# A change to a kernel

A Trainium2 kernel in Tile for eight cores. Each change is traced through the code before it is run; then its result is given, and at the end why.

## The inputs

From the reference program:

~~~python
D_MODEL = 1024
BATCH = 1
SEQ = 256
DEPTH = 2
D_PLE = 256
D_POOL = 512
D_CONV = D_MODEL - D_POOL
POOL_WINDOWS = (2, 4, 8, 16)
N_POOL_GROUPS = len(POOL_WINDOWS)
POOL_GROUP_DIM = D_POOL // N_POOL_GROUPS
CONV_WIDTH = 31
D_IN_PROJ = D_POOL + 2 * D_CONV
D_FF_DENSE = 2816
N_EXPERTS = 8
TOP_K = 2
D_FF_EXPERT = 3584
N_DENSE = (DEPTH + 1) // 2
N_MOE = DEPTH // 2
DEEPNORM_ALPHA = (2.0 * DEPTH) ** 0.25
DEEPNORM_BETA = (8.0 * DEPTH) ** -0.25
LN_EPS = 1e-5
kernel_name = "hybrid_pool_conformer_moe_deepnorm"
_drawn_inputs = setup_float32
def setup_float32(seed: int = 0) -> dict:
    key = jax.random.key(0)
    ks = iter(jax.random.split(key, 32))
    f32 = jnp.float32
    def nrm(shape, scale):
        return jax.random.normal(next(ks), shape, f32) * scale
    def gain(shape):
        return 1.0 + nrm(shape, 0.02)
    L = DEPTH
    return {
        "x": nrm((BATCH, SEQ, D_MODEL), 1.0),
        "p": nrm((DEPTH, BATCH, SEQ, D_PLE), 1.0),
        "w_in": nrm((L, D_MODEL, D_IN_PROJ), D_MODEL ** -0.5),
        "pool_w": nrm((L, N_POOL_GROUPS, POOL_GROUP_DIM, POOL_GROUP_DIM), POOL_GROUP_DIM ** -0.5),
        "pool_scale": gain((L, D_POOL)),
        "conv_w": nrm((L, CONV_WIDTH, D_CONV), CONV_WIDTH ** -0.5),
        "conv_b": nrm((L, D_CONV), 0.02),
        "conv_ln_g": gain((L, D_CONV)),
        "conv_ln_b": nrm((L, D_CONV), 0.02),
        "conv_pw": nrm((L, D_CONV, D_CONV), D_CONV ** -0.5),
        "w_out": nrm((L, D_MODEL, D_MODEL), DEEPNORM_BETA * D_MODEL ** -0.5),
        "ln1_g": gain((L, D_MODEL)),
        "ln1_b": nrm((L, D_MODEL), 0.02),
        "dense_w1": nrm((N_DENSE, D_MODEL, D_FF_DENSE), D_MODEL ** -0.5),
        "dense_w3": nrm((N_DENSE, D_MODEL, D_FF_DENSE), D_MODEL ** -0.5),
        "dense_w2": nrm((N_DENSE, D_FF_DENSE, D_MODEL), DEEPNORM_BETA * D_FF_DENSE ** -0.5),
        "router_w": nrm((N_MOE, D_MODEL, N_EXPERTS), D_MODEL ** -0.5),
        "exp_w1": nrm((N_MOE, N_EXPERTS, D_MODEL, D_FF_EXPERT), D_MODEL ** -0.5),
        "exp_w3": nrm((N_MOE, N_EXPERTS, D_MODEL, D_FF_EXPERT), D_MODEL ** -0.5),
        "exp_w2": nrm((N_MOE, N_EXPERTS, D_FF_EXPERT, D_MODEL), DEEPNORM_BETA * D_FF_EXPERT ** -0.5),
        "ln2_g": gain((L, D_MODEL)),
        "ln2_b": nrm((L, D_MODEL), 0.02),
        "ple_gate_w": nrm((L, D_MODEL, D_MODEL), D_MODEL ** -0.5),
        "ple_w": nrm((L, D_PLE, D_MODEL), DEEPNORM_BETA * D_PLE ** -0.5),
    }
def setup_float32(seed=0):
    import zlib
    import numpy as np
    out = dict(_drawn_inputs(seed))
    spreads = {}
    factors = {'pool_scale': 7.327, 'conv_b': 5.899, 'conv_ln_g': 7.109, 'conv_ln_b': 8.0}
    for name, (base, spread) in spreads.items():
        noise = np.random.default_rng([zlib.crc32(name.encode()), seed]).standard_normal(out[name].shape)
        drawn = base * np.exp(spread * noise) if base else spread * noise
        out[name] = __import__('jax').numpy.asarray(drawn.astype(out[name].dtype))
    for name, factor in factors.items():
        out[name] = (out[name] * factor).astype(out[name].dtype)
    return out
def setup_inputs():
    return {k: jnp.asarray(v).astype(jnp.bfloat16) for k, v in setup_float32(0).items()}
~~~

## The kernel

This version passes the check below. Parts that the changes do not touch are left out, as marked.

~~~python
import numpy as np
import ml_dtypes
from concourse import mybir
import concourse.bass as bass
ACT = mybir.ActivationFunctionType
OP = mybir.AluOpType
BF = mybir.dt.bfloat16
F32 = mybir.dt.float32
F32R = mybir.dt.float32r
AX = mybir.AxisListType
ALPHA = 4.0 ** 0.25
EPS = 1e-5
G = [list(range(8))]
def input_shard_spec():
    c = ("core_a", "core_b", "hbm")
    return {
        "pool_w": (None, ("core_a", "core_b"), None, "hbm"),
        "pool_scale": (None, c),
        "conv_w": (None, None, c),
        "conv_b": (None, c),
        "dense_w1": (None, None, c),
        "dense_w3": (None, None, c),
# ... lines 23 to 43 left out
def kernel(tc, ins, outs):
# ... lines 45 to 47 left out
    band_d = nc.inline_tensor(band_np, name="c_band")
    pid = nc.sync.partition_id()
    pidv = nc.vector.partition_id()
    chain = []
    gates = []
    DEPTH = 5
    SY = mybir.DependencyInfo(mybir.DependencyClass.Sync, mybir.DependencyReason.DATA)
    def load(out, in_):
        d = nc.sync.dma_start(out=out, in_=in_)
        chain.append(d)
        return d
    def wload(out, in_):
        d = nc.sync.dma_start(out=out, in_=in_)
        if len(chain) >= DEPTH:
            tc.add_manual_dep(d.ins, chain[-DEPTH].ins.name, SY, reason="pace")
        while gates:
            tc.add_manual_dep(d.ins, gates.pop().ins.name, SY, reason="gate")
        chain.append(d)
        return d
    from contextlib import ExitStack
    with ExitStack() as es:
# ... lines 69 to 74 left out
        pp = es.enter_context(tc.psum_pool(name="ps", bufs=4))
# ... lines 76 to 80 left out
        x_nat = xp.tile([128, 2, 1024], BF, name="x_nat", tag="X")
        xv = ins["x"][0].rearrange("(b p) c -> p b c", p=128)
        misc = cp.tile([128, 520], BF, name="misc")
# ... lines 84 to 91 left out
        def load_vg(i, f, halves=(0, 1)):
            if 0 in halves:
                win[i] = wp.tile([128, 8, 128], BF, name="win_vg", tag="win_vg")
            src = ins["w_in"][i].rearrange("(k p) c -> p k c", p=128)
            for q in halves:
                f(win[i][:, :, 64 * q : 64 * q + 64], src[:, :, bass.ds(pid * 64 + 512 * (q + 1), 64)])
        def load_wpl(i, f):
            src = ins["w_in"][i].rearrange("(k p) c -> p k c", p=128)
            wpl = wp.tile([128, 8, 128], BF, name="win_p", tag="win_p")
            f(wpl[:], src[:, :, bass.ds((pid // 2) * 128, 128)])
            winp[i] = wpl
        load_vg(0, load)
        load_wpl(0, load)
        cw = cp.tile([31, 2, 64], BF, name="cw")
        nc.scalar.dma_start(out=cw[:], in_=ins["conv_w"].rearrange("i k c -> k i c"))
        band = cp.tile([128, 2, 256], BF, name="band")
        load(band[:], band_d[bass.ds(pid // 2, 1), :, :, :].rearrange("o p b t -> p (o b) t"))
        GBO = cp.tile([2, 2, 128], BF, name="GBO")
        for q, n in enumerate(("ln2_g", "ln2_b")):
            nc.sync.dma_start(out=GBO[q : q + 1], in_=ins[n][:, bass.ds(pid * 128, 128)].unsqueeze(0))
        vecB = cp.tile([36, 128], BF, name="vecB")
        nc.gpsimd.memset(vecB[:], 0.0)
# ... lines 114 to 117 left out
        vecA = cp.tile([64, 128], BF, name="vecA")
        for j, n in enumerate(("ln1_g", "ln1_b", "ln2_g", "ln2_b")):
            nc.gpsimd.dma_start(out=vecA[16 * j : 16 * j + 16, :], in_=ins[n].rearrange("i (k c) -> (i k) c", c=128))
        p_nat = cp.tile([128, 2, 2, 256], BF, name="p_nat")
        nc.gpsimd.dma_start(out=p_nat[:], in_=ins["p"][:, 0].rearrange("i (b t) c -> t i b c", t=128))
        rw8 = cp.tile([8, 128, 8], BF, name="rw8")
        nc.gpsimd.dma_start(out=rw8[:], in_=ins["router_w"][0].rearrange("(k p) e -> k p e", p=128))
        plw, WM, WC = [None] * 2, [None] * 2, [None] * 2
        def load_mix(i, rest=True):
            t = a2.tile([128, 64], BF, name="plw", tag="plw")
            wload(t[:], ins["pool_w"][i, 0])
            plw[i] = t
            t = wp.tile([128, 8, 1024], BF, name="WM", tag="WM")
            srcw = ins["w_out"][i, 0:512].rearrange("(r p) c -> p r c", p=64)
            for h in range(2):
                wload(t[0:64, 4 * h : 4 * h + 4], srcw[:, 4 * h : 4 * h + 4])
            WM[i] = t
            if rest:
                load_cpw(i)
            WC[i] = wp.tile([128, 4, 1024], BF, name="WC", tag="WC")
        def load_cpw(i):
            wload(WM[i][64:128, :, 0:512], ins["conv_pw"][i].rearrange("(r p) c -> p r c", p=64))
        def load_wc(i, h):
            srcw = ins["w_out"][i, 512:1024].rearrange("(k p) c -> p k c", p=128)
            wload(WC[i][:, 2 * h : 2 * h + 2], srcw[:, 2 * h : 2 * h + 2])
        load_mix(0)
        DN = wp.tile([128, 8704], BF, name="DN", tag="DN")
# ... lines 145 to 147 left out
        def load_dense():
            wload(dw1, ins["dense_w1"][0].rearrange("(k p) c -> p k c", p=128))
            wload(dw3, ins["dense_w3"][0].rearrange("(k p) c -> p k c", p=128))
        def load_dw2a():
            wload(dw2[:, 0:2, :], ins["dense_w2"][0, 0:256].rearrange("(k p) c -> p k c", p=128))
        def load_dw2b():
            wload(dw2[0:96, 2, :], ins["dense_w2"][0, 256:352])
        ple_w = [None] * 2
        def load_ple(i):
            g = wp.tile([128, 8, 128], BF, name="gw", tag="gw")
            w = wp.tile([128, 2, 128], BF, name="pw", tag="pw")
            wload(g[:], ins["ple_gate_w"][i].rearrange("(k p) c -> p k c", p=128)[:, :, bass.ds(pid * 128, 128)])
            wload(w[:], ins["ple_w"][i].rearrange("(k p) c -> p k c", p=128)[:, :, bass.ds(pid * 128, 128)])
            ple_w[i] = g, w
        ew = []
        pieces = [(c, j, q) for c in range(14) for j in range(3) for q in range(2)]
        def load_pieces(n):
            for _ in range(int(2 * n)):
                c, j, q = pieces.pop(0)
                if j == 0 and q == 0:
                    ew.append((
                        ep.tile([128, 8, 256], BF, name="ew1", tag="ew1"),
                        ep.tile([128, 8, 256], BF, name="ew3", tag="ew3"),
                        ep.tile([128, 2, 1024], BF, name="ew2", tag="ew2"),
                    ))
                t = ew[c][j]
                if j < 2:
                    src = ins[("exp_w1", "exp_w3")[j]][0, 0, :, c * 256 : (c + 1) * 256].rearrange("(k p) f -> p k f", p=128)
                    wload(t[:, 4 * q : 4 * q + 4], src[:, 4 * q : 4 * q + 4])
                else:
                    r = c * 256 + q * 128
                    wload(t[:, q], ins["exp_w2"][0, 0, r : r + 128, :])
        onesb = cp.tile([128, 128], BF, name="onesb")
        nc.vector.memset(onesb[:], 1.0)
        ones512 = cp.tile([128, 128], BF, name="ones512")
        nc.vector.memset(ones512[:], 1.0 / 512)
        ones1024 = cp.tile([128, 128], BF, name="ones1024")
        nc.vector.memset(ones1024[:], 1.0 / 1024)
        po = [[acc_p.tile([128, 512], F32, name=f"po{jb}{q}") for q in range(2)] for jb in range(2)]
        def warm(n, rhs=None):
            for _ in range(n):
                if rhs is None:
                    nc.tensor.matmul(
                        po[0][0][:].rearrange("p (a f) -> p a f", a=4), onesb[:], onesb[:].unsqueeze(1).to_broadcast([128, 4, 128]),
                        start=True, stop=True,
                    )
                else:
                    nc.tensor.matmul(
                        po[0][0][:].rearrange("p (a f) -> p a f", a=2), onesb[:], rhs.unsqueeze(1).to_broadcast([128, 2, 256]),
                        start=True, stop=True,
                    )
        warm(6)
        sls = []
        for q in range(3):
            t = cp.tile([128, 256], F32, name=f"esl{q}")
            nc.gpsimd.memset(t[:], 0.0)
            sls.append(t)
        I2 = cp.tile([128, 64], BF, name="I2")
        nc.vector.tensor_add(I2[:], ident[:, 0:64], ident[:, 64:128])
        wT = cp.tile([128, 2, 16], BF, name="wT")
        nc.vector.memset(wT[:], 0.0)
        D = []
        def build_D(i, eng):
            d = cp.tile([128, 16, 64], BF, name=f"D{i}")
            eng.tensor_tensor(
                d[:],
                I2[:].unsqueeze(1).to_broadcast([128, 16, 64]),
                wT[:, i, :].unsqueeze(2).to_broadcast([128, 16, 64]),
                OP.mult,
            )
            D.append(d)
        X = xp.tile([128, 8, 256], BF, name="X0", tag="X")
        for q in range(4):
            pt = pp.tile([128, 2, 256], BF, name="pt", tag="mm")
# ... lines 222 to 225 left out
            if q % 2 == 0:
                nc.vector.tensor_copy(X[:, 2 * q : 2 * q + 2, :], pt[:])
            else:
                nc.scalar.copy(X[:, 2 * q : 2 * q + 2, :], pt[:])
        pt = pp.tile([64, 2, 32], BF, name="ptc", tag="mm")
# ... lines 231 to 235 left out
        VA = cp.tile([128, 64], F32, name="VA")
        VB = cp.tile([128, 36], F32, name="VB")
        VAb = cp.tile([128, 64], BF, name="VAb")
        m01 = cp.tile([128, 2], F32, name="m01")
        pT = []
        rwf = cp.tile([128, 8, 8], F32, name="rwf")
        RW = cp.tile([1, 3, 11], F32, name="RW")
        def params_b():
            pt = pp.tile([128, 36], BF, name="ptv", tag="mm")
            nc.tensor.transpose(pt[:], vecB[:], ident[0:36, 0:36])
            nc.vector.tensor_copy(VB[:], pt[:])
        def params_a():
            pt = pp.tile([128, 64], BF, name="ptv", tag="mm")
            nc.tensor.transpose(pt[:], vecA[:], ident[0:64, 0:64])
            nc.vector.tensor_copy(VA[:], pt[:])
            nc.vector.tensor_copy(VAb[:], pt[:])
            nc.vector.tensor_copy(m01[:], ident[:, 0:2])
            params_p()
            own_tokens(X, xf0)
            load_wc(0, 0)
            load_wc(0, 1)
            load_dense()
            load_dw2b()
        def params_p():
            build_D(1, nc.gpsimd)
            for i in range(2):
                pt = pp.tile([128, 2, 256], BF, name="ptp", tag="mm")
                for k in range(2):
                    for b in range(2):
                        nc.tensor.transpose(pt[:, k, b * 128 : (b + 1) * 128], p_nat[:, i, b, k * 128 : (k + 1) * 128], ident)
                t = cp.tile([128, 2, 256], BF, name=f"pT{i}")
                nc.vector.tensor_scalar(t[:], pt[:], 0.5, None, OP.mult)
                pT.append(t)
        def params_r():
            pt = pp.tile([128, 8, 8], BF, name="ptr", tag="mm")
            for e in range(8):
                nc.tensor.transpose(pt[:, e, :], rw8[:, :, e], ident[0:8, 0:8])
            nc.vector.tensor_copy(rwf[:].rearrange("p k e -> p e k"), pt[:])
            for q in range(2):
                nc.vector.memset(po[1][q][:], 0.0)
        cgbs = []
        def params_c():
            cgb = pp.tile([1, 2, 8], F32, name="cgb", tag="mm")
            for q in range(2):
                for k in range(8):
                    c = 8 + 16 * q + k
                    nc.tensor.matmul(cgb[:, q, :], VA[:, c : c + 1], rwf[:, k, :], start=(q == 0 and k == 0), stop=(q == 1 and k == 7), skip_group_check=True)
            cgbs.append(cgb)
        def params_d():
            cgb = cgbs[0]
            nc.vector.memset(RW[:], 0.0)
            for q in range(3):
                nc.vector.memset(RW[:, q, 8 + q : 9 + q], 1.0)
            nc.vector.tensor_copy(RW[:, 0:2, 0:8], cgb[:])
            nc.vector.tensor_mul(rwf[:], rwf[:], VA[:, 8:16].unsqueeze(2).to_broadcast([128, 8, 8]))
        def coll(out, in_, **kw):
            with tc.collective(replica_groups=G, shared_outs=[out], sems=1) as cc:
                (recv,) = cc.sems
                inc = cc.remote_dma_broadcast_einops(out, in_, remote_sem=recv, **kw)
                cc.wait_inc(recv, inc, acquire=[out])
        def coll_tok(out, in_):
            with tc.collective(replica_groups=G, shared_outs=[out], sems=1) as cc:
                (recv,) = cc.sems
                inc = 0
                for b in range(2):
                    inc += cc.remote_dma_broadcast_einops(
                        out[:, b], in_[16 * b : 16 * b + 16], remote_sem=recv, repeat="R j f -> S (R j) f"
                    )
                cc.wait_inc(recv, inc, acquire=[out])
        def own_tokens(X, dst):
            v = X[:].rearrange("p k (b r j) -> p k b r j", b=2, r=8)
            dv = dst[:].rearrange("p k (b j) -> p k b j", b=2)
            for b in range(2):
                nc.vector.tensor_copy(dv[:, :, b, :], v[:, :, b, bass.ds(pidv, 1), :].rearrange("p k o j -> p k (o j)"))
        def ln_tail(sl, z, T, g, b, outs_):
            n_ = sl.stop - sl.start
            bt = lambda a: a.unsqueeze(1).to_broadcast([n_, 8, 32])
            bc = lambda a: a.unsqueeze(2).to_broadcast([n_, 8, 32])
            mm = ap.tile([128, 32], F32, name="mm", tag="mm")[sl]
            nc.vector.tensor_copy(mm, T[:, 0, :])
            ve = ap.tile([128, 32], F32, name="ve", tag="ve")[sl]
# ... lines 317 to 319 left out
            sd = ap.tile([128, 32], F32, name="sd", tag="sd")[sl]
            nc.scalar.activation(sd, ve, ACT.Sqrt)
            nc.scalar.preload_act_table(ACT.Silu)
            nz = ap.tile([128, 8, 32], F32, name="nz", tag="nz")[sl]
            nc.vector.tensor_sub(nz, z, bt(mm))
            nc.vector.tensor_mul(nz, nz, bc(g))
            rs = ap.tile([128, 32], F32, name="rs", tag="rs")[sl]
            nc.vector.reciprocal(rs, sd)
            nc.vector.tensor_mul(nz, nz, bt(rs))
            return [nc.vector.tensor_add(o, nz, bc(b)) for o in outs_][0]
        bt = lambda a: a.unsqueeze(1).to_broadcast([128, 8, 32])
        bc = lambda a: a.unsqueeze(2).to_broadcast([128, 8, 32])
        def resid_z(xf, pm, jn, i):
            c0 = jn * 32 + i * 8
            zb = ap.tile([128, 8, 32], BF, name="zb", tag="zb")
            nc.vector.scalar_tensor_tensor(zb[:], xf, ALPHA, pm, OP.mult, OP.add)
            sq = ap.tile([128, 8, 32], BF, name="sq", tag="sq")
            nc.scalar.activation(sq[:], zb[:], ACT.Square)
            z = ap.tile([128, 8, 32], F32, name="z", tag="z")
            nc.vector.scalar_tensor_tensor(z[:], xf, ALPHA, pm, OP.mult, OP.add)
            zg = a2.tile([128, 8, 32], BF, name="zgb", tag="xb")
            zi = nc.vector.tensor_mul(zg[:], z[:], bc(VA[:, c0 : c0 + 8]))
            T = pp.tile([128, 2, 32], F32, name="T", tag="mm")
            for r in range(8):
# ... lines 344 to 346 left out
            ST = a2.tile([128, 48], F32, name="ST", tag="ST")
            nm = ap.tile([128, 32], F32, name="nm", tag="mm")
            nc.vector.tensor_scalar(nm[:], T[:, 0, :], -1.0, None, OP.mult)
            ve = ap.tile([128, 32], F32, name="ve", tag="ve")
            nc.vector.tensor_mul(ve[:], nm[:], nm[:])
            nc.vector.scalar_tensor_tensor(ve[:], T[:, 1, :], EPS, ve[:], OP.add, OP.subtract)
            nc.vector.tensor_scalar(ve[:], ve[:], EPS, None, OP.max)
            sd = ap.tile([128, 32], F32, name="sd", tag="sd")
            nc.scalar.activation(sd[:], ve[:], ACT.Sqrt)
            nc.scalar.preload_act_table(ACT.Silu)
            cb0 = ap.tile([128, 32], F32, name="cb0", tag="cb0")
            nc.vector.tensor_scalar(cb0[:], nm[:], m01[:, 0:1], None, OP.mult)
            nc.vector.reciprocal(ST[:, 0:32], sd[:])
            si = nc.vector.scalar_tensor_tensor(ST[:, 32:48].bitcast(BF), sd[:], m01[:, 1:2], cb0[:], OP.mult, OP.add)
            return z, zg, ST, nm, zi, si
        def coll2(o1, i1, o2, i2):
            with tc.collective(replica_groups=G, shared_outs=[o1, o2], sems=2) as cc:
                s1, s2 = cc.sems
                n1 = cc.remote_dma_broadcast_einops(o1, i1, remote_sem=s1, repeat="R p f -> S p R f")
                n2 = cc.remote_dma_broadcast_einops(o2, i2, remote_sem=s2, repeat="R p f -> S p R f")
                cc.wait_inc(s1, n1, acquire=[o1])
                cc.wait_inc(s2, n2, acquire=[o2])
        def send_z(zg, ST, name):
            Z = xp.tile([128, 8, 8, 32], BF, name=name, tag="X")
            S = ap.tile([128, 8, 48], F32, name="STr", tag="STr")
            coll2(Z[:].rearrange("p r k t -> p r (k t)"), zg[:].rearrange("p k t -> p (k t)"), S[:], ST[:])
            return Z, S
        def gb_rows(dst, w, c0, n):
            pr_ = pp.tile([2, n], F32, name="gbr", tag="mm")
            for k in range(8):
                nc.tensor.matmul(pr_[:], VAb[:, c0 + k : c0 + k + 17 : 16], w[:, k, :], start=(k == 0), stop=(k == 7))
            nc.vector.tensor_copy(dst, pr_[:])
        def mixer(i, xk, n4, xo, post, post2):
            pvg = pp.tile([128, 256], F32, name="pvg", tag="mm")
            for k in range(8):
                nc.tensor.matmul(n4(pvg[:]), win[i][:, k, :], xk(k), start=(k == 0), stop=(k == 7))
            sg = ap.tile([64, 256], F32, name="sg", tag="sg")
            nc.scalar.activation(sg[:], pvg[64:128, :], ACT.Tanh, scale=0.5)
            V2 = ap.tile([128, 288], BF, name="V2", tag="V2")
# ... lines 386 to 390 left out
            pu = pp.tile([128, 256], F32, name="pu", tag="mm")
            for k in range(8):
                nc.tensor.matmul(n4(pu[:]), winp[i][:, k, :], xk(k), start=(k == 0), stop=(k == 7))
            u = ap.tile([128, 256], BF, name="u", tag="u")
            nc.scalar.copy(u[:], pu[:])
            py = pp.tile([64, 256], F32, name="py", tag="mm")
            for k in range(8):
                nc.tensor.matmul(py[:], D[i][:, k, :], V2[:, 2 * k : 2 * k + 256], start=(k == 0), stop=False)
            post()
            pd = pp.tile([128, 2, 64], F32, name="pd", tag="mm")
            for b in range(2):
                nc.tensor.matmul(pd[:, b, :], u[:, b * 128 : (b + 1) * 128], plw[i][:], start=(b == 0), stop=(b == 1), skip_group_check=True)
            for k in range(8, 16):
                nc.tensor.matmul(py[:], D[i][:, k, :], V2[:, 2 * k : 2 * k + 256], start=False, stop=(k == 15))
            d = ap.tile([128, 2, 64], BF, name="d", tag="d")
            nc.vector.tensor_copy(d[:], pd[:])
            ym = ap.tile([128, 8, 32], BF, name="ym", tag="ym")
            perm = lambda a: a.rearrange("p s (b j) -> p b s j", b=2)
            nat = lambda a: a.rearrange("p (b s j) -> p b s j", b=2, s=8)
            nc.scalar.activation(perm(ym[64:128]), nat(py[:]), ACT.Identity, bias=VB[0:64, 32 + i : 33 + i])
            nc.scalar.preload_act_table(ACT.Sqrt)
            ppo = pp.tile([64, 256], F32, name="ppo", tag="mm")
            for b in range(2):
                nc.tensor.matmul(ppo[:], d[:, b, :], band[:, b, :], start=(b == 0), stop=(b == 1))
            gates.append(nc.vector.tensor_scalar(perm(ym[0:64]), nat(ppo[:]), VB[0:64, 34 + i : 35 + i], None, OP.mult))
            YA = a2.tile([128, 8, 32], BF, name="YA", tag="YA")
            coll(YA[:], ym[:], rearrange="R p S t -> S p R t")
            post2()
            warm(4, ym[:].rearrange("p s t -> p (s t)"))
            yc = YA[64:128]
            sq = ap.tile([128, 8, 32], BF, name="sqc", tag="sq")
            nc.scalar.activation(sq[64:128], yc, ACT.Square)
            T = pp.tile([128, 2, 32], F32, name="Tc", tag="mm")
            for r in range(8):
                nc.tensor.matmul(T[:, 0, :], ones512[64:128], YA[64:128, r, :], start=(r == 0), stop=False, skip_group_check=True)
            for r in range(8):
                nc.tensor.matmul(T[:, 1, :], ones512[64:128], sq[64:128, r, :], start=False, stop=(r == 7), skip_group_check=True)
            pm = pp.tile([128, 8, 32], F32, name="pm", tag="mm")
            for m in range(8):
                for r in range(8):
                    nc.tensor.matmul(
                        pm[:, m, :], WM[i][0:64, r, m * 128 : (m + 1) * 128], YA[0:64, r, :],
                        start=(m == 0 and r == 0), stop=False, skip_group_check=True,
                    )
            warm(8)
            sn = ap.tile([128, 8, 32], F32, name="sn", tag="sn")
            ln_tail(slice(64, 128), yc, T[64:128], VB[64:128, i * 8 : i * 8 + 8], VB[64:128, 16 + i * 8 : 24 + i * 8], [sn[64:128]])
            s = ap.tile([128, 8, 32], BF, name="s", tag="s")
            nc.scalar.activation(s[64:128], sn[64:128], ACT.Silu)
            nc.scalar.preload_act_table(ACT.Sqrt)
            pc = pp.tile([128, 4, 32], F32, name="pc", tag="mm")
            for m in range(4):
                for r in range(8):
# ... lines 444 to 447 left out
            yv = ap.tile([128, 4, 32], BF, name="yv", tag="yv")
            nc.vector.tensor_copy(yv[:], pc[:])
            for m in range(8):
                for k in range(4):
# ... lines 452 to 454 left out
                    )
            warm(2)
            return pm
        def reduce_scatter(pf_bf, mid):
            rc = xp.tile([128, 8, 256], BF, name="rc", tag="X")
            nc.scalar.preload_act_table(ACT.Sqrt)
            coll(rc[:], pf_bf[:], rearrange="R p S t -> S p R t")
            mid()
            warm(4, pf_bf[:, 0])
            ps = pp.tile([128, 256], F32, name="rs_ps", tag="mm")
            for r in range(8):
                nc.tensor.matmul(ps[:], ident, rc[:, r, :], start=(r == 0), stop=(r == 7))
            return ps[:].rearrange("p (m t) -> p m t", m=8)
        xf0 = ap.tile([128, 8, 32], F32, name="xo", tag="xo")
# ... lines 469 to 478 left out
        load_wc(1, 1)
        load_pieces(0.5)
        X1, S1 = send_z(zg1, ST1, "X1")
        x1 = ap.tile([128, 8, 32], F32, name="xn", tag="xn")
        nc.vector.tensor_add(x1[:], z1[:], bt(nm1[:]))
        nc.vector.tensor_mul(x1[:], x1[:], bc(VA[:, 0:8]))
        nc.vector.tensor_mul(x1[:], x1[:], bt(ST1[:, 0:32]))
        nc.vector.tensor_add(x1[:], x1[:], bc(VA[:, 16:24]))
        pqs = []
        wg2 = cp.tile([2, 2, 128], BF, name="wg2")
        def ple_pre(i):
            pq = pp.tile([128, 256], F32, name="pq", tag="mm")
            for k in range(2):
                nc.tensor.matmul(pq[:], ple_w[i][1][:, k, :], pT[i][:, k, :], start=(k == 0), stop=(k == 1))
            t = ap.tile([128, 256], F32, name="pqs", tag="pqs")
            nc.vector.tensor_copy(t[:], pq[:])
            pqs.append(t)
            gb_rows(wg2[:, i, :], ple_w[i][0], 32 + i * 8, 128)
        MM = (128, 128, 96)
        rowc = pp.tile([128, 6, 2], F32, name="rowc", tag="mm")
        def rows(j):
            for m in range(3):
                for k in range(8):
                    nc.tensor.matmul(
                        rowc[0 : MM[m], 2 * m + j, :], (dw1, dw3)[j][:, k, m * 128 : m * 128 + MM[m]], VAb[:, k : k + 17 : 16],
                        start=(j == 0 and m == 0 and k == 0), stop=(j == 1 and m == 2 and k == 7), skip_group_check=True,
                    )
        rows(0)
        warm(4)
        rowb = cp.tile([128, 6, 2], BF, name="rowb")
        wr = cp.tile([2, 6, 128], BF, name="wr")
        h = ap.tile([128, 3, 256], BF, name="h", tag="hd")
        r8 = lambda a: a.rearrange("p (r t) -> p r t", r=8)
        h13s = []
        def d_up(m, mid=None):
            mm = MM[m]
            h13 = pp.tile([128, 2, 256], F32, name="h13", tag="mm")
            for j, w in enumerate((dw1, dw3)):
                for k in range(8):
                    nc.tensor.matmul(
                        r8(h13[0:mm, j, :]), w[:, k, m * 128 : m * 128 + mm], X1[:, :, k, :],
                        start=(j == 0 and k == 0), stop=False, skip_group_check=True,
                    )
                if j == 0 and mid:
                    mid()
            h13s.append(h13)
        def d_fix(m):
# ... lines 526 to 532 left out
            a1 = ap.tile([128, 256], F32, name="a1", tag=("P", "Pg")[m % 2])
            nc.vector.tensor_mul(r8(a1[0:mm]), r8(h13s[m][0:mm, 0, :]), rsx)
            sl = a2.tile([128, 256], F32, name="sl", tag="sl")
            nc.scalar.activation(sl[0:mm], a1[0:mm], ACT.Silu)
            a3 = ap.tile([128, 256], F32, name="a3", tag=("Sm", "t2")[m % 2])
            nc.vector.tensor_mul(r8(a3[0:mm]), r8(h13s[m][0:mm, 1, :]), rsx)
            return sl, a3
        def d_h(m, sl, a3):
            nc.vector.tensor_mul(h[0 : MM[m], m, :], sl[0 : MM[m]], a3[0 : MM[m]])
# ... lines 542 to 546 left out
        ptw = pp.tile([2, 6, 128], BF, name="ptw", tag="mm")
        def row_t():
            for q in range(6):
                nc.tensor.transpose(ptw[:, q, 0 : MM[q // 2]], rowb[0 : MM[q // 2], q, :], ident[0 : MM[q // 2], 0 : MM[q // 2]])
            nc.scalar.copy(wr[:, 0:2, :], ptw[:, 0:2, :])
            nc.vector.tensor_copy(wr[:, 2:4, :], ptw[:, 2:4, :])
            nc.scalar.copy(wr[:, 4:6, 0:96], ptw[:, 4:6, 0:96])
# ... lines 554 to 560 left out
        d_h(2, *f2)
        def evac_pf(pf, pa, c2):
            o = pf[:].rearrange("p s (m t) -> p m s t", m=8)[:, 2 * c2 : 2 * c2 + 2]
            src = pa[:].rearrange("p j (s t) -> p j s t", s=8)
            if c2 % 2 == 0:
                return nc.vector.tensor_copy(o, src)
            return nc.scalar.copy(o, src)
        pf = xp.tile([128, 8, 256], BF, name="pf", tag="X")
        pas = []
        def d_down(c2, ms):
            if 0 in ms:
                pas.append(pp.tile([128, 2, 256], F32, name="pa", tag="mm"))
            for j in range(2):
                c = c2 * 2 + j
                for m in ms:
                    nc.tensor.matmul(
                        pas[c2][:, j, :], dw2[0 : MM[m], m, c * 128 : (c + 1) * 128], h[0 : MM[m], m, :],
                        start=(j == 0 and m == 0), stop=(m == 2), skip_group_check=True,
                    )
        for c2 in range(3):
            d_down(c2, (0, 1))
        for c2 in range(3):
            d_down(c2, (2,))
            evac_pf(pf, pas[c2], c2)
        d_down(3, (0, 1, 2))
        last = evac_pf(pf, pas[3], 3)
        gates.append(last)
        load_cpw(1)
        load_pieces(0.5)
        OD = wp.tile([128, 8704], BF, name="OD", tag="DN")
        O = [OD[:, 0:1024], OD[:, 1024:2048]]
        nc.gpsimd.memset(O[1], 0.0)
        NB = 8
        def ple(i, zg, ST, fill, fill2):
            Y2, S2 = send_z(zg, ST, "Y2")
            warm(6)
            Y2v = Y2[:].rearrange("p r k (b j) -> p k b r j", b=2)
            S2v = S2[:, :, 0:32].rearrange("p r (b j) -> p b r j", b=2)
            S2c = S2[0:2, :, 32:48].bitcast(BF).rearrange("p r (b j) -> p b r j", b=2)
            pg = pp.tile([128, 2, 256], F32, name="pg", tag="mm")
            for k in range(8):
                nc.tensor.matmul(n4(pg[:, 0, :]), ple_w[i][0][:, k, :], Y2v[:, k], start=(k == 0), stop=False, skip_group_check=True)
            warm(1)
            nc.tensor.matmul(n4(pg[:, 0, :]), wg2[:, i, :], S2c, start=False, stop=False, skip_group_check=True)
            nc.tensor.matmul(n4(pg[:, 1, :]), GBO[:, i, :], S2c, start=False, stop=True, skip_group_check=True)
            zo = ap.tile([128, 256], F32, name="zo", tag="sn")
            for b in range(2):
                nc.vector.tensor_copy(
                    n4(zo[:])[:, b], Y2v[:, bass.ds(pidv, 1), b].rearrange("p o r j -> p (o r) j")
                )
            ga_ = ap.tile([128, 256], F32, name="ga_", tag="tg1")
            nc.vector.tensor_mul(n4(ga_[:]), n4(pg[:, 0, :]), S2v)
            tg = ap.tile([128, 256], F32, name="tg", tag="nz")
            nc.scalar.activation(tg[:], ga_[:], ACT.Tanh, scale=0.5)
            nc.vector.tensor_add(zo[:], pg[:, 1, :], zo[:])
            nc.vector.tensor_mul(n4(zo[:]), n4(zo[:]), S2v)
            t2 = ap.tile([128, 256], F32, name="t2", tag="t2")
            nc.vector.scalar_tensor_tensor(t2[:], tg[:], 1.0, pqs[i][:], OP.add, OP.mult)
            y3b = ap.tile([128, 256], BF, name="y3b", tag="x3b")
            fill()
            warm(4)
            gates.append(nc.vector.tensor_add(y3b[:], zo[:], t2[:]))
            fill2()
            return y3b
        n4 = lambda a: a.rearrange("p (b r j) -> p b r j", b=2, r=8)
        ps = reduce_scatter(pf, lambda: ple_pre(0))
        _, zg2, ST2, _, zi, si = resid_z(x1[:], ps, 1, 0)
        gates.append(zi)
        load_vg(1, wload, (1,))
        gates.append(si)
        load_pieces(2)
        x3b = ple(0, zg2, ST2, params_c, params_d)
        X3 = xp.tile([128, 8, 256], BF, name="X3", tag="X")
        coll(X3[:], x3b[:], repeat="R p f -> S p R f")
        load_pieces(4.5)
        warm(7, x3b[:])
        x3 = ap.tile([128, 8, 32], F32, name="x3", tag="xo")
        gb1 = p_nat[:].rearrange("p i b c -> p (i b c)")
        def fill1():
            own_tokens(X3, x3)
            for q, n in enumerate(("ln1_g", "ln1_b")):
                nc.sync.dma_start(out=gb1[q : q + 1, :], in_=ins[n][1:2, :])
            load_pieces(6)
        pm = mixer(1, lambda k: X3[:, k, :], lambda a: a, x3, lambda: None, fill1)
        z = ap.tile([128, 8, 32], F32, name="z", tag="z")
        zb = ap.tile([128, 8, 32], BF, name="zb", tag="zb")
        nc.vector.scalar_tensor_tensor(zb[:], x3[:], ALPHA, pm[:], OP.mult, OP.add)
        sq = ap.tile([128, 8, 32], BF, name="sq", tag="sq")
        nc.scalar.activation(sq[:], zb[:], ACT.Square)
        nc.vector.scalar_tensor_tensor(z[:], x3[:], ALPHA, pm[:], OP.mult, OP.add)
        zg = a2.tile([128, 8, 32], BF, name="zgb", tag="xb")
        nc.vector.tensor_mul(zg[:], z[:], bc(VA[:, 8:16]))
        T = pp.tile([128, 2, 32], F32, name="T", tag="mm")
        for r in range(8):
            nc.tensor.matmul(T[:, 0, :], ones1024[:], zb[:, r, :], start=(r == 0), stop=False, skip_group_check=True)
        for r in range(8):
            nc.tensor.matmul(T[:, 1, :], ones1024[:], sq[:, r, :], start=False, stop=(r == 7), skip_group_check=True)
        yt = ap.tile([32, 8, 128], BF, name="yt", tag="yt")
        ptys = []
        for hh_ in range(2):
            pty = pp.tile([32, 4, 128], BF, name="pty", tag="mm")
            for k in range(4):
                nc.tensor.transpose(pty[:, k, :], zg[:, 4 * hh_ + k, :], ident)
            ptys.append(pty)
        nc.scalar.copy(yt[:, 0:4], ptys[0][:])
        pl = pp.tile([32, 11], F32, name="pl", tag="mm")
        for k in range(8):
            nc.tensor.matmul(pl[:, 0:8], z[:, k, :], rwf[:, k, :], start=(k == 0), stop=False, skip_group_check=True)
        nm = ap.tile([128, 32], F32, name="nm", tag="mm")
        nc.vector.tensor_scalar(nm[:], T[:, 0, :], -1.0, None, OP.mult)
        ve = ap.tile([128, 32], F32, name="ve", tag="ve")
        nc.vector.tensor_mul(ve[:], nm[:], nm[:])
        nc.vector.scalar_tensor_tensor(ve[:], T[:, 1, :], EPS, ve[:], OP.add, OP.subtract)
        nc.vector.tensor_scalar(ve[:], ve[:], EPS, None, OP.max)
        sd = ap.tile([128, 32], F32, name="sd", tag="sd")
# ... lines 676 to 678 left out
        rs = ap.tile([128, 32], F32, name="rs", tag="rs")
        nc.vector.reciprocal(rs[:], sd[:])
        for q, t in enumerate((nm, sd, rs)):
            nc.tensor.matmul(pl[:], t[0:1, :], RW[:, q, :], start=False, stop=(q == 2), skip_group_check=True)
        L = ap.tile([32, 11], F32, name="L", tag="L")
        nc.vector.tensor_copy(L[:], pl[:])
        m8 = ap.tile([32, 8], F32, name="m8", tag="m8")
        i8 = ap.tile([32, 8], mybir.dt.uint32, name="i8", tag="i8")
        nc.vector.max(m8[:], L[:, 0:8])
        dm = ap.tile([32, 1], F32, name="dm", tag="dm")
        nc.vector.tensor_scalar(dm[:], m8[:, 0:1], m8[:, 1:2], L[:, 10:11], OP.subtract, OP.mult)
        nc.vector.max_index(i8[:], m8[:], L[:, 0:8])
        i8f = ap.tile([32, 8], F32, name="i8f", tag="i8f")
        nc.vector.tensor_copy(i8f[:], i8[:])
        th = ap.tile([32, 1], F32, name="th", tag="th")
        nc.scalar.activation(th[:], dm[:], ACT.Tanh, scale=0.5)
        ga = ap.tile([32, 11], F32, name="ga", tag="ga")
        nc.vector.tensor_copy(ga[:, 8:11], L[:, 8:11])
        w12 = ap.tile([32, 2], F32, name="w12", tag="w12")
        gb = ap.tile([32, 8], F32, name="gb", tag="gb")
        nc.vector.tensor_scalar(w12[:, 0:1], th[:], 0.5, 0.5, OP.mult, OP.add)
        nc.vector.tensor_scalar(w12[:, 1:2], th[:], -0.5, 0.5, OP.mult, OP.add)
        nc.vector.tensor_scalar(ga[:, 0:8], iota8[0:32], i8f[:, 0:1], w12[:, 0:1], OP.is_equal, OP.mult)
        nc.vector.tensor_scalar(gb[:], iota8[0:32], i8f[:, 1:2], w12[:, 1:2], OP.is_equal, OP.mult)
        gi = nc.vector.tensor_add(ga[:, 0:8], ga[:, 0:8], gb[:])
        gates.append(cpy)
        load_pieces(0.5)
        gates.append(gi)
        load_pieces(10)
        load_ple(1)
        GA = ap.tile([128, 2, 11], F32, name="GA", tag="GA")
        XT = xp.tile([128, 2, 1024], BF, name="XT", tag="X")
        ytf = yt[:].rearrange("p k c -> p (k c)")
        with tc.collective(replica_groups=G, shared_outs=[XT[:], GA[:]], sems=2) as cc:
            sx, sg = cc.sems
            ix = ig = 0
            for b in range(2):
                ix += cc.remote_dma_broadcast_einops(XT[:, b], ytf[16 * b : 16 * b + 16], remote_sem=sx, repeat="R j f -> S (R j) f")
            for b in range(2):
                ig += cc.remote_dma_broadcast_einops(GA[:, b], ga[16 * b : 16 * b + 16], remote_sem=sg, repeat="R j f -> S (R j) f")
            cc.wait_inc(sg, ig, acquire=[GA[:]])
            cc.wait_inc(sx, ix, acquire=[XT[:]])
        nsb = ap.tile([128, 2, 128], BF, name="nsb", tag="sq")
        nc.vector.memset(nsb[:], 0.0)
        y1 = ap.tile([128, 8, 32], F32, name="xn", tag="xn")
        nc.vector.tensor_add(y1[:], z[:], bt(nm[:]))
        nc.vector.tensor_mul(y1[:], y1[:], bc(VA[:, 8:16]))
        nc.vector.tensor_mul(y1[:], y1[:], bt(rs[:]))
        nc.vector.tensor_add(y1[:], y1[:], bc(VA[:, 24:32]))
        warm(4)
        hps = []
        for q in range(3):
            t = pp.tile([128, 2, 256], F32, name="eh13", tag="mm")
            nc.scalar.activation(t[:, 1, :], iota, ACT.Copy, scale=0.0)
            hps.append(t)
        gap_ = GA[:, :, bass.ds(pidv, 1)].rearrange("p b o -> p (b o)")
        mkb = ap.tile([128, 2], BF, name="mkb", tag="mkb")
        nc.vector.tensor_scalar(mkb[:], gap_, 0.0, None, OP.is_gt)
        gate = ap.tile([128, 2], F32, name="gate", tag="gate")
        nc.vector.tensor_copy(gate[:], gap_)
        nc.vector.tensor_copy(nsb[:, :, 0:2], GA[:, :, 8:10])
        pr = pp.tile([128, 4], F32, name="pr", tag="mm")
        nc.tensor.matmul(pr[:, 2:3], onesb[:], mkb[:, 0:1], start=True, stop=False, skip_group_check=True)
        nc.tensor.matmul(pr[:, 2:3], onesb[:], mkb[:, 1:2], start=False, stop=False, skip_group_check=True)
        nc.tensor.matmul(pr[:, 0:1], tri, mkb[:, 0:1], start=False, stop=False, skip_group_check=True)
        nc.tensor.matmul(pr[:, 1:2], onesb[:], mkb[:, 0:1], start=False, stop=False, skip_group_check=True)
        nc.tensor.matmul(pr[:, 1:2], tri, mkb[:, 1:2], start=False, stop=True, skip_group_check=True)
        cnt = ap.tile([1, 2], mybir.dt.int32, name="cnt", tag="cnt")
        nc.vector.tensor_scalar(cnt[:, 0:1], pr[0:1, 2:3], 1.0, None, OP.max)
        nc.vector.tensor_scalar(cnt[:, 1:2], pr[0:1, 2:3], 128.0, 511.0, OP.is_gt, OP.mult)
        rk = ap.tile([128, 2], F32, name="rk", tag="rk")
        nc.vector.scalar_tensor_tensor(rk[:], mkb[:], -256.0, pr[:, 0:2], OP.mult, OP.add)
        P = ap.tile([128, 2, 256], BF, name="P", tag="P")
        Pg = ap.tile([128, 2, 256], BF, name="Pg", tag="Pg")
# ... lines 753 to 756 left out
        for en, eng in engs.items():
# ... lines 758 to 760 left out
            if en == "pe":
                eng.move_shape([r0], [[(1, rn)]])
            else:
                r1 = eng.shape_register(1)
                eng.move_shape([r0, r1], [[(1, rn)], [(1, rn), (256, 2)]])
                dyn[en].append(r1)
        def more_regs(en):
            eng = engs[en]
            rb = eng.value_load(cnt[0:1, 1:2], min_val=0, max_val=511)
            r = eng.shape_register(2)
            if en == "pe":
                r2 = eng.shape_register(1)
                eng.move_shape([r2, r], [[(1, rb + 1)], [(1, (rb + 1) // 2 + 1 - (rb + 1) // 512)]])
                dyn[en] += [r2, r]
            else:
                eng.move_shape([r], [[(1, rb + 1)]])
                dyn[en].append(r)
        dy = lambda a, en, j=0: a.shape_from_register(dyn[en][j])
        for b in range(2):
            nc.gpsimd.tensor_scalar(Pg[:, b, :], iota, rk[:, b : b + 1], gate[:, b : b + 1], OP.is_equal, OP.mult)
        XG = xp.tile([128, 8, 256], BF, name="XG", tag="X")
        R = pp.tile([128, 256], F32, name="R", tag="mm")
        for b in range(2):
            nc.tensor.matmul(dy(R[:], "pe"), nsb[:, b, :], dy(P[:, b, :], "pe"), start=(b == 0), stop=(b == 1))
        Rb = ap.tile([128, 256], BF, name="Rb", tag="zb")
        nc.vector.tensor_copy(dy(Rb[:], "dve"), dy(R[:], "dve"))
        pas = []
        def gat(kp):
            if kp < 2:
                pa = po[0][kp][:].rearrange("p (j t) -> p j t", j=2)
            else:
                pa = pp.tile([128, 2, 256], F32, name="pxg", tag="mm")[:]
            for j in range(2):
                k = kp * 2 + j
                for b in range(2):
                    nc.tensor.matmul(
                        dy(pa[:, j, :], "pe"), XT[:, b, k * 128 : (k + 1) * 128], dy(P[:, b, :], "pe"),
                        start=(j == 0 and b == 0), stop=False, skip_group_check=True,
                    )
            pas.append(pa)
        def gat2(kp):
            pa = pas[kp]
            for j in range(2):
                k = kp * 2 + j
                nc.tensor.matmul(dy(pa[:, j, :], "pe"), gb1[:, k * 128 : (k + 1) * 128], dy(Rb[:], "pe"), start=False, stop=True, skip_group_check=True)
            if kp % 2 == 1:
                nc.vector.tensor_copy(dy(XG[:, 2 * kp : 2 * kp + 2, :], "dve", 1), dy(pa, "dve", 1))
            else:
                nc.scalar.activation(dy(XG[:, 2 * kp : 2 * kp + 2, :], "act", 1), dy(pa, "act", 1), ACT.Copy)
        gat(0)
        gat(1)
        gat2(0)
        gat2(1)
        for kp in (2, 3):
            gat(kp)
            gat2(kp)
        NF = 28
        def up(f):
            a, b3, _ = ew[f // 2]
            h13 = hps[f % 3]
            ff = f % 2
            for j, w in enumerate((a, b3)):
                for k in range(8):
                    nc.tensor.matmul(dy(h13[:, j, :], "pe"), w[:, k, ff * 128 : (ff + 1) * 128], dy(XG[:, k, :], "pe"), start=(k == 0), stop=(k == 7))
            sl = sls[f % 3]
            nc.scalar.activation(dy(sl[:], "act"), dy(h13[:, 0, :], "act"), ACT.Silu)
            hh = a2.tile([128, 256], BF, name="ehh", tag="ehh")
            nc.vector.tensor_mul(hh[:], sl[:], h13[:, 1, :])
            return hh
        def down(f, hh):
            e2 = ew[f // 2][2]
            ff = f % 2
            for q in range(2):
                nc.tensor.matmul(
                    po[0][q][:], hh[:, 0:128], e2[:, ff, q * 512 : (q + 1) * 512],
                    start=(f == 0), stop=(f == NF - 1), skip_group_check=True,
                )
            for q in range(2):
                nc.tensor.matmul(
                    dy(po[1][q][:], "pe", 1), hh[:, 128:256], dy(e2[:, ff, q * 512 : (q + 1) * 512], "pe", 1),
                    start=(f == 0), stop=(f == NF - 1), skip_group_check=True,
                )
        prev = None
        for f in range(NF):
            hh = up(f)
            if f == 0:
                for en in engs:
                    more_regs(en)
            if prev is not None:
                down(f - 1, prev)
                if f % 2 == 0 and (f - 1) // 2 + NB < 14:
                    load_pieces(3)
            prev = hh
            if f == 3:
                ptS = pp.tile([128, 2, 256], BF, name="ptS", tag="mm")
                for jb in range(2):
                    for b in range(2):
                        nc.tensor.transpose(ptS[:, jb, b * 128 : (b + 1) * 128], Pg[:, b, jb * 128 : (jb + 1) * 128], ident)
                Sm = ap.tile([128, 2, 256], BF, name="Sm", tag="Sm")
                for jb in range(2):
                    nc.scalar.copy(
                        Sm[:, jb].rearrange("p (s b j) -> p b s j", s=8, b=2), ptS[:, jb].rearrange("p (b s j) -> p b s j", s=8, b=2)
                    )
        down(NF - 1, prev)
        nc.vector.tensor_copy(O[0][:, 0:512], po[0][0][:])
        nc.scalar.copy(O[0][:, 512:1024], po[0][1][:])
        nc.vector.tensor_copy(dy(O[1][:, 0:512], "dve", 2), dy(po[1][0][:], "dve", 2))
        nc.scalar.activation(dy(O[1][:, 512:1024], "act", 2), dy(po[1][1][:], "act", 2), ACT.Copy)
        pf = xp.tile([128, 8, 256], BF, name="pf2", tag="X")
        for c2 in range(4):
            pa = pp.tile([128, 2, 256], F32, name="pa2", tag="mm")
            for j in range(2):
                c = c2 * 2 + j
                nc.tensor.matmul(pa[:, j, :], O[0][:, c * 128 : (c + 1) * 128], Sm[:, 0, :], start=True, stop=False)
                nc.tensor.matmul(dy(pa[:, j, :], "pe", 2), O[1][:, c * 128 : (c + 1) * 128], dy(Sm[:, 1, :], "pe", 2), start=False, stop=True)
            evac_pf(pf, pa, c2)
        ps = reduce_scatter(pf, lambda: ple_pre(1))
        _, zg4, ST4, _, _, _ = resid_z(y1[:], ps, 1, 1)
        y3b = ple(1, zg4, ST4, lambda: None, lambda: None)
        ot = ap.tile([128, 2, 128], BF, name="ot", tag="yt")
        for b in range(2):
            pt = pp.tile([128, 128], BF, name="ptf", tag="mm")
            nc.tensor.transpose(pt[:], y3b[:, b * 128 : (b + 1) * 128], ident)
            (nc.vector.tensor_copy, nc.scalar.copy)[b](ot[:, b, :], pt[:])
        OUTt = xp.tile([128, 2, 8, 128], BF, name="OUT", tag="X")
        coll(OUTt[:], ot[:], repeat="R p b f -> S p b R f")
        OUT = OUTt[:].rearrange("p b r f -> p b (r f)")
        ov = outs[0][0].rearrange("(b p) c -> p b c", p=128)
        nc.sync.dma_start(out=ov[:, 0, :], in_=OUT[:, 0])
        nc.scalar.dma_start(out=ov[:, 1, :], in_=OUT[:, 1])
~~~

## The check

Each version is built for the chip and then run in the instruction-level simulator with its race detector on. The run must end, and the outputs must be finite and agree with the reference within bounds. A version can fail by a data race, a semaphore race, a deadlock, NaN or inf, wrong values, a read of memory that it has not written, or a refusal by the build. The simulator fills memory that was never written with NaN and refuses most reads of bytes that still belong to an earlier tile. Tile gives a tile its slot at its first write; tiles of one tag take their slots in the order in which the code first writes them, while other ready work may be reordered; a deadlock over slots is found when the kernel is built.

## Change 1, to the kernel above

~~~diff
--- before.py
+++ after.py
@@ -416,7 +416,7 @@
             YA = a2.tile([128, 8, 32], BF, name="YA", tag="YA")
             coll(YA[:], ym[:], rearrange="R p S t -> S p R t")
             post2()
-            warm(4, ym[:].rearrange("p s t -> p (s t)"))
+            warm(4 if i == 0 else 7, ym[:].rearrange("p s t -> p (s t)"))
             yc = YA[64:128]
             sq = ap.tile([128, 8, 32], BF, name="sqc", tag="sq")
             nc.scalar.activation(sq[64:128], yc, ACT.Square)
@@ -600,7 +600,6 @@
             pg = pp.tile([128, 2, 256], F32, name="pg", tag="mm")
             for k in range(8):
                 nc.tensor.matmul(n4(pg[:, 0, :]), ple_w[i][0][:, k, :], Y2v[:, k], start=(k == 0), stop=False, skip_group_check=True)
-            warm(1)
             nc.tensor.matmul(n4(pg[:, 0, :]), wg2[:, i, :], S2c, start=False, stop=False, skip_group_check=True)
             nc.tensor.matmul(n4(pg[:, 1, :]), GBO[:, i, :], S2c, start=False, stop=True, skip_group_check=True)
             zo = ap.tile([128, 256], F32, name="zo", tag="sn")
@@ -632,7 +631,7 @@
         x3b = ple(0, zg2, ST2, params_c, params_d)
         X3 = xp.tile([128, 8, 256], BF, name="X3", tag="X")
         coll(X3[:], x3b[:], repeat="R p f -> S p R f")
-        load_pieces(4.5)
+        load_pieces(4)
         warm(7, x3b[:])
         x3 = ap.tile([128, 8, 32], F32, name="x3", tag="xo")
         gb1 = p_nat[:].rearrange("p i b c -> p (i b c)")
@@ -720,11 +719,6 @@
             cc.wait_inc(sx, ix, acquire=[XT[:]])
         nsb = ap.tile([128, 2, 128], BF, name="nsb", tag="sq")
         nc.vector.memset(nsb[:], 0.0)
-        y1 = ap.tile([128, 8, 32], F32, name="xn", tag="xn")
-        nc.vector.tensor_add(y1[:], z[:], bt(nm[:]))
-        nc.vector.tensor_mul(y1[:], y1[:], bc(VA[:, 8:16]))
-        nc.vector.tensor_mul(y1[:], y1[:], bt(rs[:]))
-        nc.vector.tensor_add(y1[:], y1[:], bc(VA[:, 24:32]))
         warm(4)
         hps = []
         for q in range(3):
@@ -786,10 +780,7 @@
         nc.vector.tensor_copy(dy(Rb[:], "dve"), dy(R[:], "dve"))
         pas = []
         def gat(kp):
-            if kp < 2:
-                pa = po[0][kp][:].rearrange("p (j t) -> p j t", j=2)
-            else:
-                pa = pp.tile([128, 2, 256], F32, name="pxg", tag="mm")[:]
+            pa = po[kp // 2][kp % 2][:].rearrange("p (j t) -> p j t", j=2)
             for j in range(2):
                 k = kp * 2 + j
                 for b in range(2):
@@ -807,12 +798,9 @@
                 nc.vector.tensor_copy(dy(XG[:, 2 * kp : 2 * kp + 2, :], "dve", 1), dy(pa, "dve", 1))
             else:
                 nc.scalar.activation(dy(XG[:, 2 * kp : 2 * kp + 2, :], "act", 1), dy(pa, "act", 1), ACT.Copy)
-        gat(0)
-        gat(1)
-        gat2(0)
-        gat2(1)
-        for kp in (2, 3):
+        for kp in range(4):
             gat(kp)
+        for kp in range(4):
             gat2(kp)
         NF = 28
         def up(f):
@@ -846,6 +834,12 @@
             if f == 0:
                 for en in engs:
                     more_regs(en)
+            if f == 4:
+                y1 = ap.tile([128, 8, 32], F32, name="xn", tag="xn")
+                nc.vector.tensor_add(y1[:], z[:], bt(nm[:]))
+                nc.vector.tensor_mul(y1[:], y1[:], bc(VA[:, 8:16]))
+                nc.vector.tensor_mul(y1[:], y1[:], bt(rs[:]))
+                nc.vector.tensor_add(y1[:], y1[:], bc(VA[:, 24:32]))
             if prev is not None:
                 down(f - 1, prev)
                 if f % 2 == 0 and (f - 1) // 2 + NB < 14:
@@ -883,8 +877,13 @@
             nc.tensor.transpose(pt[:], y3b[:, b * 128 : (b + 1) * 128], ident)
             (nc.vector.tensor_copy, nc.scalar.copy)[b](ot[:, b, :], pt[:])
         OUTt = xp.tile([128, 2, 8, 128], BF, name="OUT", tag="X")
-        coll(OUTt[:], ot[:], repeat="R p b f -> S p b R f")
-        OUT = OUTt[:].rearrange("p b r f -> p b (r f)")
+        with tc.collective(replica_groups=G, shared_outs=[OUTt[:, 0], OUTt[:, 1]], sems=2) as cc:
+            incs = [
+                cc.remote_dma_broadcast_einops(OUTt[:, b], ot[:, b], remote_sem=cc.sems[b], repeat="R p f -> S p R f")
+                for b in range(2)
+            ]
+            for b in range(2):
+                cc.wait_inc(cc.sems[b], incs[b], acquire=[OUTt[:, b]])
         ov = outs[0][0].rearrange("(b p) c -> p b c", p=128)
-        nc.sync.dma_start(out=ov[:, 0, :], in_=OUT[:, 0])
-        nc.scalar.dma_start(out=ov[:, 1, :], in_=OUT[:, 1])
+        for b in range(2):
+            (nc.sync, nc.scalar)[b].dma_start(out=ov[:, b, :], in_=OUTt[:, b].rearrange("p r f -> p (r f)"))
~~~

### Trace

1. The hunks, in order:
   - (a) `mixer`: the second warm-up goes from 4 to 7 matmuls when `i == 1`. It reads `ym` and writes PSUM tile `po[0][0]`.
   - (b) `ple`: `warm(1)` is removed, which also wrote `po[0][0]`.
   - (c) After `coll(X3[:], ...)`: `load_pieces(4.5)` becomes `load_pieces(4)`. This touches the `pieces` list, the `ew` tiles (tags `ew1`, `ew3`, `ew2`) and the `chain` pacing.
   - (d), (h) The five lines that build `y1` (tag `xn`) move from just after the token collective to trip `f == 4`. They read `z`, `nm`, `rs`, `VA`.
   - (e) `gat`: every `pa` is now `po[kp // 2][kp % 2]`. The `pxg` tiles (tag `mm`) go.
   - (f) The gather order is now four `gat`, then four `gat2`.
   - (g) The final collective has two sends and two semaphores, one per half of `OUTt`. Two output DMAs follow.

2. Hunks (a) and (b). `warm` with `rhs` writes `po[0][0]` viewed as `[128, 2, 256]`, 512 fp32 columns, one bank, each matmul `start=True, stop=True`. Could an extra one destroy a live sum? In `mixer(1)` no result is held in `po[0][0]`, whose first real use is `gat(0)`. The operand `ym` is complete: both halves are written before `coll(YA[:], ym[:], ...)`. In `ple`, the removed matmul stood between two matmuls on `pg`, a different bank, and no wait hung on it. Both hunks are harmless.

3. Hunk (c), the piece count. The list is `[(c, j, q) for c in range(14) for j in range(3) for q in range(2)]`, so 14 × 3 × 2 = 84 entries. Each call pops `int(2 * n)`.
   - Before the expert loop, the passing kernel calls `load_pieces` with 0.5, 0.5, 2, 4.5, 6, 0.5 and 10. That is 24, or 48 pops, which is exactly chunks 0 to 7 and agrees with `NB = 8`.
   - In the loop, `if f % 2 == 0 and (f - 1) // 2 + NB < 14` holds at f = 2, 4, 6, 8, 10, 12, where the left side is 8 to 13. Each trip pops 6, so 36 in all. 48 + 36 = 84.
   
   Could an omitted line hold another `load_pieces`? The printed calls of the passing kernel already empty the list, and a further call with a positive count would end in `pieces.pop(0)` on an empty list. The omitted lines therefore pop nothing.

4. The same count after the change. The calls before the loop sum to 23.5, so 47 pops. The next piece is then index 47, which is (7, 2, 1).
   - f = 2 pops (7,2,1), (8,0,0), (8,0,1), (8,1,0), (8,1,1), (8,2,0).
   - f = 6, a middle trip, pops (9,2,1) and then (10,0,0) to (10,2,0).
   - f = 12, the last, pops (12,2,1) and then (13,0,0) to (13,2,0). That makes 83 pops.
   - f = 14 gives (13) // 2 + 8 = 14, which is not below 14, so nothing loads.
   
   Index 83, the piece (13, 2, 1), is never popped. No hunk adds the missing half unit elsewhere.

5. Does anything read the missing piece? It would have run `wload(t[:, q], ins["exp_w2"][0, 0, r : r + 128, :])` with `t = ew[13][2]`, q = 1 and r = 13 × 256 + 128 = 3456. That fills `ew2[:, 1, :]`, which is 1024 bf16 per partition. The final call `down(NF - 1, prev)` has f = 27: `e2 = ew[27 // 2][2]` is `ew[13][2]` and `ff = 1`. It reads `e2[:, ff, q * 512 : (q + 1) * 512]` for q = 0 and 1, with all 128 partitions as the moving operand. Those are exactly the unwritten bytes. The jb = 0 matmuls use a static shape, so the read happens whatever the token count.

6. Does a different write cover those bytes under this tile? The tile `ew[13][2]` is created when (13, 0, 0) is popped at f = 12, and its first and only write is `t[:, 0]` from (13, 2, 0). That gives it its slot. If the pool has fewer than 14 slots, the other half still belongs to an earlier chunk's `ew2`; if it has 14, the half was never written. The declaration of `ep` is among the lines left out, but both cases end in a refused or unfilled read.

7. The shifted loads before that. Is any other piece late? (7,2,1) arrives in program order at f = 2, and its reader is `down(15)`. (8,2,1) arrives at f = 4, and its reader is `down(17)`. Slot order also holds: chunk 8 is first written at f = 2, after `down(1)`, chunk 0's last reader. No cycle appears from the shift.

8. Hunks (d) and (h). Are `z`, `nm` and `rs` still alive at f = 4? Their tags are `z`, `mm` (in `ap`) and `rs`. Between the old and new places the printed tiles use `mkb`, `gate`, `cnt`, `rk`, `P`, `Pg`, `zb`, `ehh`, `Sm` and similar, none of these three. The next tiles of tags `z` and `mm` come in `resid_z(y1[:], ps, 1, 1)`, after the loop. Tag `xn` was held by `x1`, last read in the first `resid_z(x1[:], ps, 1, 0)`. `y1` is assigned at f = 4, before that later call. This closes.

9. Hunks (e) and (f). The pairs for kp = 0 to 3 are `po[0][0]`, `po[0][1]`, `po[1][0]`, `po[1][1]`, each 512 fp32, one bank. In `gat`, `start=(j == 0 and b == 0)` clears the bank's bits once. The j = 1 columns then find clear bits and overwrite, and `gat2` adds with `start=False`. The Trainium skill's PSUM page describes this first-matmul idiom over disjoint columns. Interleaving four banks is safe because a clear reaches one bank only. Does the gather residue in `po[1]` leak later? `down(0)` uses `start=True` on both, and the evacuation reads `dy(po[1][0][:], "dve", 2)`, rb + 1 columns. The PE shape register is 1 column for rb = 0, and 256 columns by 2 groups (`(rb + 1) // 2 + 1 - (rb + 1) // 512` = 256 for rb = 511) is not the one used there; index 1 is `r2`, rb + 1 columns, the same width. Every column read is rewritten. The evacuations of `pa` precede `down(0)` in the code, and Tile orders accesses to one bank.

10. Hunk (g). Each send moves `ot[:, b]` `[128, 128]` into `OUTt[:, b]` `[128, 8, 128]`. Could one half's wait be met by the other's increments? Each half has its own `cc.sems[b]` and its own `incs[b]`, and `acquire` names the matching half. Both DMAs read only an acquired half. Dropping `pxg` only lowers pressure on the four `mm` slots.

11. Weighing. Hunks (a), (b), (d) to (h) close on printed lines. Hunk (c) drops one half-piece that nothing restores, so the last down projection is expected to read `ew[13][2][:, 1]`, which was never written under its tile, on every schedule. The simulator should refuse that read before any output can be compared, so wrong values would come only second.

Verdict before the run: it reads memory that it has not written, or goes out of bounds (chance of passing: 3 in 100).

### Result

The version read memory that it had not written, or went out of bounds.

~~~text
concourse.bass_interp.WorkerFailure: Worker process crashed during simulation: 1 (exit code 1), 2 (exit code 1), 3 (exit code 1), 4 (exit code 1), 5 (exit code 1), 6 (exit code 1), 7 (exit code 1), 8 (exit code 1)
Worker 1 raised RuntimeError: Attempt to read data for sbuf tensor ew2_1866 (id: 212) accessed memory that's potentially conflicting with
- ew2_1308 (line 171, id: 160)
(The other workers' errors are in this exception's `raised`, and on stderr.)
~~~

## Trying a fix

Steps 4 to 6 found it: ew2_1866 is likely ew[13][2], whose second half is never loaded, and ew2_1308 (line 171, id 160) the earlier chunk still owning those bytes. One half unit must return before the loop; fill1 leaves the reduced load after X3 intact.

~~~diff
--- before.py
+++ after.py
@@ -640,5 +640,5 @@
             for q, n in enumerate(("ln1_g", "ln1_b")):
                 nc.sync.dma_start(out=gb1[q : q + 1, :], in_=ins[n][1:2, :])
-            load_pieces(6)
+            load_pieces(6.5)
         pm = mixer(1, lambda k: X3[:, k, :], lambda a: a, x3, lambda: None, fill1)
         z = ap.tile([128, 8, 32], F32, name="z", tag="z")
~~~

The calls before the loop again make 48 pops, and with the 36 inside it all 84 pieces are loaded, so both halves of ew[13][2] are written before `down(27)`. The half unit only moves from before `mixer` into `fill1`, behind a gate written earlier, so no waiting cycle appears. Chunks 0 to 7 stay before the loop. The remaining risk is a fault in the gather banks or the split output collective that the crash hid. Chance of passing: 91 in 100.

The patched version passed the check.

The pass confirms that the missing half unit was the fault, and the patch cures it: the last piece is loaded again (it was not run on a chip). Against the first kernel it moves one piece, (2, 1, 0), from before `mixer` into `fill1`, where as the first `wload` it takes the gate that `mixer` has just appended. Every later piece is popped by the same call as in the first kernel. It keeps the smaller load after `X3` and gives up only that the half unit is issued later than in the first kernel. `load_pieces(10)` raised by a half would also complete the count. The other hunks passed together; none was tested alone.

## Why change 1 failed

The rule comes from the stated check: most reads of bytes that still belong to an earlier tile are refused, and writing one half of a tile does not fill the other. Before the change, the calls' total alone protected these lines, since it emptied `pieces` exactly. By the code, a chip would be harmed too: the last 128 rows of `exp_w2` would be replaced by another chunk's rows, giving wrong sums (not run).

The trace in hindsight. The forecast before the change's run was right. Steps 3 to 5 decided it, and their counts hold on recounting.

Step 9 is false in "256 columns by 2 groups": for "pe", `move_shape` gives `r` the single pair `(1, (rb + 1) // 2 + 1 - (rb + 1) // 512)`, and the pair `(256, 2)` belongs to `r1` on the other engines. Its "index 1 is `r2`, rb + 1 columns" agrees with `dyn[en] += [r2, r]`, provided the left-out lines put `r0` alone before them.

Step 6 left the pool depth open; the message shows that the slots are fewer than 14, since an earlier `ew2` tile held the slot, but does not give their number. Step 1's "second warm-up" is not borne out by the printed lines: the changed call is the first `warm` printed in `mixer`, and nothing turns on this. Step 8's lifetimes and step 10's separate semaphores agree with the patched version's pass, which keeps those changes but does not test either alone.

To carry over. When a change alters one call that draws from a shared list of loads, recount every pop up to the end of the list, and check that the last tile's final piece is still written before its reader.
